# A change to a kernel

A Trainium2 kernel in Tile for eight cores. Each change is traced through the code before it is run; then its result is given, and at the end why.

## The inputs

From the reference program:

~~~python
D_MODEL = 1024
BATCH = 1
SEQ = 256
DEPTH = 2
HEAD_DIM = 64
A_GROUPS = 4
A_CHUNK = 128
A_GROUP_DIM = 128
A_WIDTH = A_GROUPS * A_GROUP_DIM
B_PATTERNS = ((128, 1), (512, 4), (2048, 16))
B_GROUPS = len(B_PATTERNS)
B_HEADS_PER_GROUP = 4
B_WIDTH = B_GROUPS * B_HEADS_PER_GROUP * HEAD_DIM
B_OUT = B_HEADS_PER_GROUP * HEAD_DIM
B_QBLOCK = 128
C_HEADS = 8
C_WIDTH = C_HEADS * HEAD_DIM
C_QBLOCK = 128
N_BRANCH = 3
SPLIT_A = 2 * A_WIDTH
SPLIT_B = SPLIT_A + 3 * B_WIDTH
SPLIT_C = SPLIT_B + 3 * C_WIDTH
IN_COLS = SPLIT_C + N_BRANCH * D_MODEL
D_FF = 2816
EPS = 1e-6
kernel_name = "hybrid_gated_gmlp_dilated_stickbreaking_block"
_first_inputs = setup_float32
_narrow_inputs = setup_float32
~~~

The reference program's inputs, by name, type and shape, before any split over the cores:

~~~text
x: bfloat16 [1, 256, 1024]
ffn1_pre_g: bfloat16 [2, 1024]
ffn1_wi: bfloat16 [2, 1024, 5632]
ffn1_wo: bfloat16 [2, 2816, 1024]
ffn1_post_g: bfloat16 [2, 1024]
mix_pre_g: bfloat16 [2, 1024]
w_in: bfloat16 [2, 1024, 7936]
a_ln_g: bfloat16 [2, 512]
a_ln_b: bfloat16 [2, 512]
a_ws: bfloat16 [2, 4, 128, 128]
a_bs: bfloat16 [2, 4, 128]
w_pa: bfloat16 [2, 512, 1024]
w_pb: bfloat16 [2, 256, 1024]
w_pc: bfloat16 [2, 512, 1024]
w_o: bfloat16 [2, 1024, 1024]
mix_post_g: bfloat16 [2, 1024]
ffn2_pre_g: bfloat16 [2, 1024]
ffn2_wi: bfloat16 [2, 1024, 5632]
ffn2_wo: bfloat16 [2, 2816, 1024]
ffn2_post_g: bfloat16 [2, 1024]
~~~

## The kernel

This version passes the check below. Lines that stand in the diff are not repeated here, as marked.

~~~python
from concourse import mybir, bass
BF = mybir.dt.bfloat16
F32 = mybir.dt.float32
I32 = mybir.dt.int32
ALU = mybir.AluOpType
ACT = mybir.ActivationFunctionType
AX = mybir.AxisListType
EPS = 1e-6
NEG = -1e30
SA, SB, SC = 1024, 3328, 4864
M8 = ("core_a", "core_b", "hbm")
def input_shard_spec():
    spec = {"x": (None, None, M8)}
    for g in ("ffn1_pre_g", "ffn1_post_g", "mix_pre_g", "mix_post_g", "ffn2_pre_g", "ffn2_post_g",
              "a_ln_g", "a_ln_b"):
        spec[g] = (None, M8)
    for w in ("ffn1_wo", "ffn2_wo", "w_pa", "w_pb", "w_pc", "w_o"):
        spec[w] = (None, None, M8)
    spec["a_ws"] = (None, ("core_a", "core_b"), None, None)
    spec["a_bs"] = (None, ("core_a", "core_b"), None)
    return spec
def kernel(tc, ins, outs):
    nc = tc.nc
    out = outs[0]
    pid = nc.partition_id()
    with tc.sbuf_pool(name="sb", bufs=1) as pool, tc.sbuf_pool(name="wk", bufs=2) as wk, \
            tc.psum_pool(name="ps", bufs=1) as pp:
        Body(tc, nc, ins, out, pid, pool, wk, pp).run()
class Body:
    def __init__(s, tc, nc, ins, out, pid, pool, wk, pp):
        s.tc, s.nc, s.ins, s.out, s.pid, s.pool, s.wk, s.pp = tc, nc, ins, out, pid, pool, wk, pp
        s.n = 0
        s.chunks = []
        s.gscr = s.T([1, 4], F32, "gscr")
    def T(s, shape, dt, name):
        return s.pool.tile(shape, dt, name=name)
    def W(s, shape, dt, tag):
        s.n += 1
        return s.wk.tile(shape, dt, name=f"{tag}_{s.n}", tag=tag, bufs=2 if tag in ("gs", "th", "pp", "aa", "xt", "xg", "xn", "V2", "Rc", "q", "gg") else 1)
    def bank(s, dt=F32):
        s.n += 1
        return s.pp.tile([128, 512 if dt == F32 else 1024], dt, name=f"bk_{s.n}", tag="bk", bufs=6)
    def load_ffn(s, l, f):
        nc, pid = s.nc, s.pid
        wi, wo = s.ins[f"ffn{f}_wi"], s.ins[f"ffn{f}_wo"]
        g = s.pool.tile([128, 8, 352], BF, name=f"wg{f}{l}", tag="wg", bufs=3)
        u = s.pool.tile([128, 8, 352], BF, name=f"wu{f}{l}", tag="wu", bufs=3)
        o = s.pool.tile([128, 8, 3, 128], BF, name=f"wo{f}{l}", tag="wo", bufs=3)
        def wic(dst, h, off):
            ks = slice(4 * h, 4 * h + 4)
            s.chunks.append(lambda: nc.sync.dma_start(out=dst[:, ks], in_=wi[l, 512 * h:512 * h + 512, bass.ds(pid * 352 + off, 352)].rearrange("(k p) c -> p k c", p=128)))
        for h in range(2):
            wic(g, h, 0)
            wic(u, h, 2816)
        wv = wo[l].rearrange("(r f) c -> f r c", r=8)
        def woc():
            for h in range(2):
                nc.sync.dma_start(out=o[:, 4 * h:4 * h + 4, 0:2], in_=wo[l].rearrange("(r f) c -> r f c", r=8)[4 * h:4 * h + 4, 0:256].rearrange("r (p j) c -> p r (j c)", j=2))
        s.chunks.append(woc)
        s.chunks.append(lambda: nc.sync.dma_start(out=o[0:96, :, 2], in_=wv[256:352]))
        return g, u, o
    def load_mix(s, l):
        nc, pid, ins = s.nc, s.pid, s.ins
        w = s.pool.tile([128, 8, 1280], BF, name=f"win{l}", tag="win", bufs=1)
        src = ins["w_in"]
        def col(dst, base, n):
            s.chunks.append(lambda: nc.sync.dma_start(out=w[:, :, dst:dst + n], in_=src[l, :, bass.ds(base, n)].rearrange("(k p) c -> p k c", p=128)))
        hd = (pid // 2) * 64
        col(576, pid * 64 + 512, 64)
        col(640, pid * 64 + (SB + 1024), 64)
        for g in range(3):
            col(704 + 64 * g, hd + (SA + 1536 + 256 * g), 64)
        col(256, hd + (SA + 512), 64)
        col(320, pid * 64 + SB, 64)
        col(384, hd + (SA + 768 + 512), 64)
        col(448, pid * 64 + (SB + 512), 64)
        col(0, hd + SA, 64)
        col(64, hd + (SA + 256), 64)
        col(128, hd + (SA + 768), 64)
        col(192, hd + (SA + 768 + 256), 64)
        col(512, pid * 64, 64)
        for g in range(3):
            col(896 + 128 * g, pid * 128 + (SC + 1024 * g), 128)
        wac = s.T([128, 8, 128], BF, f"wac{l}")
        s.chunks.append(lambda: nc.sync.dma_start(out=wac[64:128], in_=ins["w_pc"][l].rearrange("(r p) c -> p r c", p=64)))
        s.chunks.append(lambda: nc.sync.dma_start(out=wac[0:64], in_=ins["w_pa"][l].rearrange("(r p) c -> p r c", p=64)))
        wb = s.T([64, 4, 128], BF, f"wb{l}")
        s.chunks.append(lambda: nc.sync.dma_start(out=wb[:], in_=ins["w_pb"][l].rearrange("(r p) c -> p r c", p=64)))
        wo = s.T([128, 8, 128], BF, f"wom{l}")
        s.chunks.append(lambda: nc.sync.dma_start(out=wo[:], in_=ins["w_o"][l].rearrange("(r p) c -> p r c", p=128)))
        return w, wac, wb, wo
    def pump(s, n, gate=None):
        if not s.chunks:
            return
        if gate is not None:
            t = s.gscr[0:1, 0:1]
            if gate.dtype != F32:
                t = s.gscr[0:1, 0:1].bitcast(BF)[0:1, 0:1]
# ... lines 99 to 188 stand in the diff
            for f in (1, 2):
                names += [(f"a{f}{l}{j}", [128, 8, 256], BF, f"act{j}") for j in range(3)]
                names += [(f"s{f}{l}", [128, 8, 2], F32, None)]
                names += [(f"x{f}{l}", [128, 8, 256], BF, "x"), (f"r{f}{l}", [128, 8, 2], F32, None)]
            names += [(f"ln{l}", [128, 8, 4], F32, None), (f"a{l}", [64, 8, 256], BF, "ya"), (f"c{l}", [128, 8, 256], BF, "yc"),
                      (f"b{l}", [64, 8, 128], BF, "yb"), (f"m{l}", [128, 8, 256], BF, "mg"), (f"sm{l}", [128, 8, 2], F32, None),
                      (f"xm{l}", [128, 8, 256], BF, "x"), (f"rm{l}", [128, 8, 2], F32, None)]
        names = [n for n in names if n[0] not in ("x21", "r21")]
        names += [("s0", [128, 8, 2], F32, None), ("x0", [128, 8, 256], BF, "x")]
        names += [(f"o{t}", [128, 8, 128], BF, None) for t in range(2)]
        xo = {"x0": 0, "x10": 1, "xm0": 0, "x20": 1, "x11": 0, "xm1": 1}
        s.ex, bufs = {}, {}
        for i, (n, sh, dt, tag) in enumerate(names):
            tag = n if tag is None else (f"xg{xo[n]}" if tag == "x" else tag)
            if tag not in bufs:
                bufs[tag] = s.T(sh, dt, "r_" + tag)
            s.ex[n] = (i, bufs[tag])
        return len(names), [b[:] for b in bufs.values()]
    def send(s, name, src, lo=0, hi=None):
        i, buf = s.ex[name]
        o = buf[lo:hi] if hi is not None else buf[:]
        inc = s.cc.remote_dma_broadcast_einops(o, src, remote_sem=s.cc.sems[i], repeat="R p f -> S p R f")
        s.cc.wait_inc(s.cc.sems[i], inc, acquire=[buf[:]])
# ... lines 212 to 219 stand in the diff
        return o
    def finish_R(s, r):
        nc = s.nc
        ss = s.rsum(r, "ssr")
        s.V2 = s.W([128, 2], F32, "V2")
# ... lines 225 to 230 stand in the diff
        s.Rb = s.W([128, 256], F32, "Rb")
        nc.scalar.copy(s.Rb[:], b[:, 0:256])
    def xg_send(s, name, xg):
        nc = s.nc
        xt = s.W([128, 256], BF, "xt")
# ... lines 236 to 264 stand in the diff
                nc.gpsimd.tensor_tensor(out=xp[:, t], in0=s.x[:, t], in1=s.pre[:, i + 1], op=ALU.mult)
        c4 = s.W([128, 2], F32, "c4")
        if epsV2:
            nc.vector.tensor_scalar(out=c4[:], in0=s.V2[:], scalar1=4 * EPS, scalar2=None, op0=ALU.mult)
        else:
            nc.vector.memset(c4[:], 4 * EPS)
        for t in range(2):
            if not last:
                nc.vector.tensor_tensor(out=ygn[:, t], in0=y[t], in1=s.pn[:, i], op=ALU.mult)
# ... lines 274 to 279 stand in the diff
        nc.gpsimd.tensor_tensor(out=q[:], in0=v1[:], in1=s.mh[:], op=ALU.pow)
        xn = s.W([128, 2, 128], BF if last else F32, "xfin" if last else "xn")
        def do_xn():
            for t in range(2):
                nc.vector.scalar_tensor_tensor(out=xn[:, t], in0=yg[:, t], scalar=q[:, t:t + 1], in1=s.x[:, t], op0=ALU.mult, op1=ALU.add)
        if last:
            for t in range(2):
                nc.vector.scalar_tensor_tensor(out=xn[:, t], in0=yg[:, t], scalar=q[:, t:t + 1], in1=s.x[:, t], op0=ALU.mult, op1=ALU.add)
                O = s.send(f"o{t}", xn[:, t])
                nc.sync.dma_start(out=s.out[0, 128 * t:128 * t + 128, :].rearrange("p (r d) -> p r d", r=8), in_=O[:])
            return None
        st2 = s.T([128, 2], F32, f"st2_{sname}")
        xg = s.W([128, 2, 128], BF, "xg")
        def do_xg():
# ... lines 294 to 309 stand in the diff
    def ffn(s, l, f, X, W, pumps):
        nc = s.nc
        wg, wu, wo = W
        s.pump(pumps[0], X[0:1, 0, 0:1])
        acts = []
        for j in range(3):
            m = 128 if j < 2 else 96
            cs = slice(j, 256, 2) if j < 2 else slice(256, 352)
# ... lines 318 to 323 stand in the diff
            nc.vector.tensor_tensor(out=gs[0:m], in0=bg[0:m, 0:256], in1=s.Rb[0:m], op=ALU.mult)
            th = s.W([128, 256], F32, "th")
            nc.scalar.activation(th[0:m], gs[0:m], ACT.Tanh, scale=0.5)
            p = s.W([128, 256], F32, "pp")
            nc.vector.scalar_tensor_tensor(out=p[0:m], in0=th[0:m], scalar=1.0, in1=gs[0:m], op0=ALU.add, op1=ALU.mult)
# ... lines 329 to 335 stand in the diff
        for j in range(3):
            m = 128 if j < 2 else 96
            for t in range(2):
# ... lines 339 to 345 stand in the diff
        s.pump(pumps[0], X[0:1, 0, 0:1])
        def proj(m, c0):
            b = s.bank()
            for k in range(8):
                nc.tensor.matmul(b[0:m, 0:256], lhsT=w[:, k, c0:c0 + m], rhs=X[:, k, :], start=(k == 0), stop=(k == 7))
# ... lines 351 to 362 stand in the diff
        x2 = s.W([128, 2, 64], F32, "vx2")
        nc.scalar.activation(x2[:], av[:], ACT.Square)
        wv = s.W([128, 2, 64], F32, "vw")
        nc.vector.tensor_scalar(out=wv[:], in0=x2[:], scalar1=0.044715, scalar2=1.0, op0=ALU.mult, op1=ALU.add)
        iv = s.W([128, 2, 64], F32, "vi")
        nc.vector.tensor_tensor(out=iv[:], in0=wv[:], in1=av[:], op=ALU.mult)
        tv = s.W([128, 2, 64], F32, "vth")
# ... lines 370 to 385 stand in the diff
        nc.tensor.matmul(zc[:, 128:256], lhsT=t2[64:128, 128:256], rhs=t3[64:128, 255:127:-1], start=True, stop=False)
        nc.tensor.matmul(zc[:, 128:256], lhsT=s.idb[:], rhs=s.mc[:], start=False, stop=True)
        nc.tensor.matmul(zc[:, 256:384], lhsT=t2[64:128, 128:256], rhs=t3[64:128, 127::-1], start=True, stop=True)
        b1 = proj(128, 128)
        th = s.W([128, 384], F32, "cth")
        nc.scalar.activation(th[:], zc[:, 0:384], ACT.Tanh, scale=1.0 / 16)
        qo = bass.ds(s.qoff, 128)
        nc.vector.tensor_tensor(out=t2[0:64, 0:128], in0=b2[0:64, qo], in1=s.Rb[0:64, qo], op=ALU.mult)
        t0 = s.W([128, 128], BF, "t0")
        nc.vector.tensor_tensor(out=t0[:], in0=b0[:, qo], in1=s.Rb[:, qo], op=ALU.mult)
        u = s.W([128, 384], F32, "cu")
        nc.vector.tensor_scalar(out=u[:], in0=th[:], scalar1=-0.5, scalar2=0.5, op0=ALU.mult, op1=ALU.add)
        t1 = s.W([128, 256], BF, "t1")
        nc.vector.tensor_tensor(out=t1[:], in0=b1[:, 0:256], in1=s.Rb[:], op=ALU.mult)
        bu = proj(64, 512)
        s.n += 1
        sb = s.pp.tile([128, 1024], F32, name=f"sb{s.n}", tag="sc", bufs=1)
        order = (0, 2, 1)
        for i, g in enumerate(order):
            qt, kt = (t0, t1) if g < 2 else (t2, t3)
            p0 = 64 if g == 1 else 0
            nc.tensor.matmul(sb[:, 256 * i:256 * i + 256], lhsT=qt[p0:p0 + 64, 0:128], rhs=kt[p0:p0 + 64, :], start=True, stop=False)
            nc.tensor.matmul(sb[:, 256 * i:256 * i + 256], lhsT=s.idb[:], rhs=s.bm[:, g], start=False, stop=True)
        bg = [proj(128, 896)]
# ... lines 410 to 415 stand in the diff
        nc.vector.tensor_scalar(out=nm[:], in0=mx[:], scalar1=-0.125, scalar2=None, op0=ALU.mult)
# ... lines 417 to 447 stand in the diff
            for i in range(3):
                ii = 3 * h + i
                nc.tensor.matmul(bt[:, 128 * i:128 * i + 128], lhsT=pe[:, 128 * ii:128 * ii + 128], rhs=dgb[:], start=True, stop=True)
            if h == 0:
# ... lines 452 to 525 stand in the diff
        W = {}
        W["f1", 0] = s.load_ffn(0, 1)
        W["m", 0] = s.load_mix(0)
        W["f2", 0] = s.load_ffn(0, 2)
        W["f1", 1] = s.load_ffn(1, 1)
        P = PUMPS
# ... lines 532 to 538 stand in the diff
            W["m", 1] = s.load_mix(1)
            W["f2", 1] = s.load_ffn(1, 2)
            X = s.ffn(0, 2, X, W["f2", 0], P[2])
            X = s.ffn(1, 1, X, W["f1", 1], P[3])
# ... lines 543 to 546 stand in the diff
~~~

## The check

Each version is built for the chip and then run in the instruction-level simulator with its race detector on. The run must end, and the outputs must be finite and agree with the reference within bounds. A version can fail by a data race, a semaphore race, a deadlock, NaN or inf, wrong values, a read of memory that it has not written, or a refusal by the build. The simulator fills memory that was never written with NaN and refuses most reads of bytes that still belong to an earlier tile. Tile gives a tile its slot at its first write; tiles of one tag take their slots in the order in which the code first writes them, while other ready work may be reordered; a deadlock over slots is found when the kernel is built. The race detector takes semaphore waits and drains, with what follows from them, as order. Queue order serves between TensorE's matmuls and transposes, except in the row-tile case below; on another engine it does not order a compute instruction's write after an earlier compute instruction's read, whatever the distance. It also counts as data races, when nothing orders them, two engines on one PSUM bank and 32-partition quadrant, reads included; two matmuls from different row tiles of one tiling mode into one bank and quadrant; and two Pool instructions in which different Q7 cores both read or both write the same 16 partitions, the cores being counted from each operand's start partition. A wait on an engine's compute instruction covers its earlier compute instructions. Most reads of SBUF or PSUM bytes last written under another tensor's name are refused, padding included.

## Change 1, to the kernel above

~~~diff
--- before.py
+++ after.py
@@ -99,90 +99,107 @@
             s.nc.sync.dma_start(out=t, in_=gate)
         for _ in range(min(n, len(s.chunks))):
             s.chunks.pop(0)()
+    GN = ("ffn1_pre_g", "mix_pre_g", "ffn2_pre_g", "ffn1_post_g", "mix_post_g", "ffn2_post_g")
     def setup(s):
         nc, ins = s.nc, s.ins
+        nc.scalar.preload_act_table_set("exp_and_others")
         s.x = s.T([128, 2, 128], F32, "x0")
         xin = s.T([128, 2, 128], BF, "xin")
-        nc.scalar.dma_start(out=xin[:], in_=ins["x"][0].rearrange("(t p) d -> p t d", p=128))
-        gr = s.T([1, 6, 2, 128], BF, "gr")
-        gn = ("ffn1_pre_g", "mix_pre_g", "ffn2_pre_g", "ffn1_post_g", "mix_post_g", "ffn2_post_g")
-        for i, g in enumerate(gn):
-            nc.scalar.dma_start(out=gr[:, i], in_=ins[g][:, :].rearrange("(o l) c -> o l c", o=1))
+        nc.sync.dma_start(out=xin[:], in_=ins["x"][0].rearrange("(t p) d -> p t d", p=128))
+        s.gr = s.T([1, 6, 2, 128], BF, "gr")
+        for i, g in enumerate(s.GN):
+            nc.scalar.dma_start(out=s.gr[:, i], in_=ins[g][:, :].rearrange("(o l) c -> o l c", o=1))
+        s.pump(4)
         s.onesb = s.T([128, 128], BF, "onesb")
         nc.vector.memset(s.onesb[:], 1.0)
         s.onesf = s.T([128, 128], F32, "onesf")
         nc.vector.memset(s.onesf[:], 1.0)
+        s.zer = s.T([128, 384], F32, "zer")
+        nc.vector.memset(s.zer[:], 0.0)
+        s.zb = s.T([128, 512], BF, "zb")
+        nc.vector.memset(s.zb[:], 0.0)
+        s.mh = s.T([128, 2], F32, "mh")
+        nc.vector.memset(s.mh[:], -0.5)
         s.idf = s.T([128, 128], F32, "idf")
         nc.gpsimd.affine_select(out=s.idf[:], in_=s.onesf[:], pattern=[[-1, 128]], compare_op=ALU.is_equal, fill=0.0, base=0, channel_multiplier=1)
         s.idb = s.T([128, 128], BF, "idb")
         nc.vector.tensor_copy(s.idb[:], s.idf[:])
-        s.mh = s.T([128, 2], F32, "mh")
-        nc.vector.memset(s.mh[:], -0.5)
+        s.lb2 = s.T([2, 2, 64], BF, "lb2")
+        nc.vector.memset(s.lb2[:], 1.0)
+        s.mc = s.T([128, 128], BF, "mc")
+        dl = s.W([128, 384], I32, "cth")
+        nc.gpsimd.iota(dl[:], pattern=[[-1, 384]], base=128, channel_multiplier=1)
+        bm = s.W([128, 3, 384], BF, "gt")
+        nc.gpsimd.affine_select(out=bm[:, 0], in_=s.zer[:], pattern=[[1, 384]], compare_op=ALU.is_ge, fill=NEG, base=0, channel_multiplier=-1)
+        for g, d in ((1, 4), (2, 16)):
+            md = s.W([128, 384], I32, "cu" if g == 1 else "pc")
+            nc.vector.tensor_scalar(out=md[:], in0=dl[:], scalar1=d - 1, scalar2=None, op0=ALU.bitwise_and)
+            nc.vector.tensor_scalar(out=bm[:, g], in0=md[:], scalar1=0, scalar2=NEG, op0=ALU.not_equal, op1=ALU.mult)
+        s.bc = s.W([128, 3, 384], BF, "m1")
+        for g in range(3):
+            nc.gpsimd.affine_select(out=s.bc[:, g], in_=bm[:, g], pattern=[[-1, 384]], compare_op=ALU.is_ge, fill=NEG, base=128, channel_multiplier=1)
+        nc.gpsimd.affine_select(out=s.mc[:], in_=s.zer[:, 0:128], pattern=[[1, 128]], compare_op=ALU.is_gt, fill=NEG, base=-127, channel_multiplier=1)
         s.pre, s.post, s.pn = (s.T([128, 6, 128], F32, n) for n in ("pre", "post", "pn"))
-        for h in range(3):
-            b = s.bank()
-            nc.tensor.matmul(b[:, 0:512], lhsT=s.onesb[0:1, :], rhs=gr[0:1, 2 * h:2 * h + 2].rearrange("o i l c -> o (i l c)"), start=True, stop=True)
-            for i in range(2):
-                for l in range(2):
-                    g = 2 * h + i
-                    dst = (s.pre if g < 3 else s.post)[:, 3 * l + g % 3, :]
-                    src = b[:, 256 * i + 128 * l:256 * i + 128 * l + 128]
-                    if g in (3, 5):
-                        nc.scalar.mul(dst, src, 0.5)
-                    else:
-                        nc.scalar.copy(dst, src)
+        s.gain_rows(0)
         nc.vector.tensor_copy(s.x[:], xin[:])
-    def setup2(s):
+    def gain_rows(s, g):
+        nc = s.nc
+        b = s.bank()
+        nc.tensor.matmul(b[:, 0:256], lhsT=s.onesb[0:1, :], rhs=s.gr[0:1, g].rearrange("o l c -> o (l c)"), start=True, stop=True)
+        for l in range(2):
+            dst = (s.pre if g < 3 else s.post)[:, 3 * l + g % 3, :]
+            if g in (3, 5):
+                nc.scalar.mul(dst, b[:, 128 * l:128 * l + 128], 0.5)
+            else:
+                nc.scalar.copy(dst, b[:, 128 * l:128 * l + 128])
+    def setup2a(s):
         nc, ins = s.nc, s.ins
-        for i in range(5):
-            nc.gpsimd.tensor_tensor(out=s.pn[:, i], in0=s.post[:, i], in1=s.pre[:, i + 1], op=ALU.mult)
-        gl = s.T([2, 64], BF, "gl")
-        nc.scalar.dma_start(out=gl[:], in_=ins["a_ln_g"][:, :])
+        s.gl = s.T([2, 64], BF, "gl")
+        nc.scalar.dma_start(out=s.gl[:], in_=ins["a_ln_g"][:, :])
         s.ws = s.T([128, 2, 128], BF, "ws")
         nc.scalar.dma_start(out=s.ws[:], in_=ins["a_ws"][:, 0].rearrange("l t q -> t l q"))
-        s.lb2 = s.T([2, 2, 64], BF, "lb2")
-        nc.gpsimd.memset(s.lb2[:], 1.0)
         nc.scalar.dma_start(out=s.lb2[0:1], in_=ins["a_ln_b"][:, :].rearrange("(o l) c -> o l c", o=1))
         s.wb2 = s.T([2, 2, 128], BF, "wb2")
         nc.scalar.dma_start(out=s.wb2[1:2], in_=ins["a_bs"][:, 0].rearrange("(o l) c -> o l c", o=1))
-        s.mc = s.T([128, 128], BF, "mc")
-        zer = s.T([128, 384], F32, "zer")
-        s.zer = zer
-        nc.gpsimd.memset(zer[:], 0.0)
-        nc.gpsimd.affine_select(out=s.mc[:], in_=zer[:, 0:128], pattern=[[1, 128]], compare_op=ALU.is_gt, fill=NEG, base=-127, channel_multiplier=1)
+        s.bm = s.T([128, 3, 256], BF, "bmx")
+        s.qoff = (nc.vector.partition_id() % 2) * 128
+        nc.vector.tensor_copy(s.bm[:], s.bc[:, :, bass.ds(128 - s.qoff, 256)])
+        for g in (3, 1, 4, 2, 5):
+            s.gain_rows(g)
+        for i in range(5):
+            nc.vector.tensor_tensor(out=s.pn[:, i], in0=s.post[:, i], in1=s.pre[:, i + 1], op=ALU.mult)
+    def setup2b(s):
+        nc = s.nc
         b = s.bank(BF)
-        nc.tensor.transpose(b[0:64, 0:2], gl[:], s.idb[0:2, 0:2])
+        nc.tensor.transpose(b[0:64, 0:2], s.gl[:], s.idb[0:2, 0:2])
         s.lg = s.T([64, 2], F32, "lg")
         nc.vector.tensor_copy(s.lg[:], b[0:64, 0:2])
-        dl = s.W([128, 384], I32, "cth")
-        nc.gpsimd.iota(dl[:], pattern=[[-1, 384]], base=128, channel_multiplier=1)
-        bm = s.W([128, 3, 384], BF, "gt")
-        nc.gpsimd.affine_select(out=bm[:, 0], in_=zer[:], pattern=[[1, 384]], compare_op=ALU.is_ge, fill=NEG, base=0, channel_multiplier=-1)
-        for g, d in ((1, 4), (2, 16)):
-            md = s.W([128, 384], I32, "cu")
-            nc.vector.tensor_scalar(out=md[:], in0=dl[:], scalar1=d - 1, scalar2=None, op0=ALU.bitwise_and)
-            nc.vector.tensor_scalar(out=bm[:, g], in0=md[:], scalar1=0, scalar2=NEG, op0=ALU.not_equal, op1=ALU.mult)
-        s.bm = s.T([128, 3, 256], BF, "bmx")
-        bc = s.W([128, 3, 384], BF, "m1")
-        for g in range(3):
-            nc.gpsimd.affine_select(out=bc[:, g], in_=bm[:, g], pattern=[[-1, 384]], compare_op=ALU.is_ge, fill=NEG, base=128, channel_multiplier=1)
-        s.qoff = (nc.vector.partition_id() % 2) * 128
-        nc.vector.tensor_copy(s.bm[:], bc[:, :, bass.ds(128 - s.qoff, 256)])
         s.wT = s.T([128, 2, 128], BF, "wT")
         s.ab = s.T([64, 2, 256], F32, "ab")
+        wm = s.T([128, 2, 128], BF, "wm")
         for l in range(2):
-            wm = s.T([128, 128], BF, f"wm{l}")
-            nc.gpsimd.affine_select(out=wm[:], in_=s.ws[:, l], pattern=[[-1, 128]], compare_op=ALU.is_ge, fill=0.0, base=0, channel_multiplier=1)
-            b = s.bank(BF)
-            nc.tensor.transpose(b[:, 0:128], wm[:], s.idb[:])
-            nc.vector.tensor_copy(s.wT[:, l], b[:, 0:128])
-            b = s.bank()
-            nc.tensor.matmul(b[0:1, 0:128], lhsT=s.onesb[:, 0:1], rhs=s.wT[:, l], start=True, stop=True)
-            nc.vector.tensor_copy(s.wb2[0:1, l], b[0:1, 0:128])
-            b = s.bank()
-            nc.tensor.matmul(b[0:64, 0:128], lhsT=s.lb2[:, l], rhs=s.wb2[:, l], start=True, stop=True)
-            for t in range(2):
-                nc.scalar.copy(s.ab[:, l, 128 * t:128 * t + 128], b[0:64, 0:128])
+            nc.gpsimd.affine_select(out=wm[:, l], in_=s.ws[:, l], pattern=[[-1, 128]], compare_op=ALU.is_ge, fill=0.0, base=0, channel_multiplier=1)
+        b = s.bank(BF)
+        for l in range(2):
+            nc.tensor.transpose(b[:, 128 * l:128 * l + 128], wm[:, l], s.idb[:])
+        nc.vector.tensor_copy(s.wT[:], b[:, 0:256])
+        b = s.bank()
+        nc.tensor.matmul(b[0:1, 0:256], lhsT=s.onesb[:, 0:1], rhs=s.wT[:], start=True, stop=True)
+        nc.vector.tensor_copy(s.wb2[0:1], b[0:1, 0:256])
+        b = s.bank()
+        for l in range(2):
+            nc.tensor.matmul(b[0:64, 128 * l:128 * l + 128], lhsT=s.lb2[:, l], rhs=s.wb2[:, l], start=True, stop=True)
+        for l in range(2):
+            for t in range(2):
+                nc.scalar.copy(s.ab[:, l, 128 * t:128 * t + 128], b[0:64, 128 * l:128 * l + 128])
+    def warm(s, n, ev):
+        nc = s.nc
+        b = s.bank()
+        for _ in range(n):
+            if ev.dtype == F32:
+                nc.tensor.matmul(b[0:2, 0:128], lhsT=ev, rhs=s.idf[:], start=True, stop=True)
+            else:
+                nc.tensor.matmul(b[:, 0:512], lhsT=ev, rhs=s.zb[:], start=True, stop=True)
     def make_exchanges(s):
         names = []
         for l in range(2):
@@ -212,8 +229,9 @@
         return buf
     def sq_cols(s, src, dst):
         for t in range(2):
-            sq = s.W([128, 128], F32, f"sqs{t}")
+            sq = s.W([128, 128], BF, f"sqs{t}")
             s.nc.scalar.activation(sq[:], src[t], ACT.Square, accum_out=dst[:, t:t + 1])
+        return sq
     def rsum(s, r, tag, n=2):
         o = s.W([128, n], F32, tag)
         s.nc.vector.tensor_reduce(out=o[:], in_=r[:].rearrange("p r f -> p f r"), axis=AX.X, op=ALU.add)
@@ -225,6 +243,8 @@
         nc.vector.tensor_scalar(out=s.V2[:], in0=ss[:], scalar1=1.0 / 1024, scalar2=EPS, op0=ALU.mult, op1=ALU.add)
         s.Rc = s.W([128, 2], F32, "Rc")
         nc.gpsimd.tensor_tensor(out=s.Rc[:], in0=s.V2[:], in1=s.mh[:], op=ALU.pow)
+    def bcast_R(s):
+        nc = s.nc
         b = s.bank()
         for t in range(2):
             nc.tensor.matmul(b[:, 128 * t:128 * t + 128], lhsT=s.Rc[:, t:t + 1].to_broadcast([128, 128]), rhs=s.idf[:], start=True, stop=True)
@@ -236,29 +256,31 @@
         b = s.bank()
         for t in range(2):
             nc.tensor.matmul(b[:, 128 * t:128 * t + 128], lhsT=xg[t], rhs=s.idb[:], start=True, stop=True)
-        nc.vector.tensor_copy(xt[:], b[:, 0:256])
+        nc.vector.tensor_copy(xt[:, 0:128], b[:, 0:128])
+        nc.scalar.copy(xt[:, 128:256], b[:, 128:256])
         s.last_xt = xt
         return s.send(name, xt[:])
     def start(s):
         nc = s.nc
+        xg = s.W([128, 2, 128], BF, "xg")
+        for t in range(2):
+            nc.vector.tensor_tensor(out=xg[:, t], in0=s.x[:, t], in1=s.pre[:, 0], op=ALU.mult)
+        X = s.xg_send("x0", [xg[:, t] for t in range(2)])
         st = s.T([128, 2], F32, "st0")
         s.sq_cols([s.x[:, t] for t in range(2)], st)
-        xg = s.W([128, 2, 128], BF, "xg")
-        for t in range(2):
-            nc.vector.tensor_tensor(out=xg[:, t], in0=s.x[:, t], in1=s.pre[:, 0], op=ALU.mult)
-        X = s.xg_send("x0", [xg[:, t] for t in range(2)])
         r = s.send("s0", st[:])
-        s.pump(2, s.last_xt[0:1, 0:1])
-        s.setup2()
+        s.pump(3, s.last_xt[0:1, 0:1])
+        s.setup2a()
         s.finish_R(r)
         return X
-    def residual(s, y, i, names, epsV2, r_first):
+    def residual(s, y, i, names, epsV2, rp):
         nc = s.nc
         sname, xname, rname = names
         last = i == 5
         st = s.T([128, 2], F32, f"st_{sname}")
-        s.sq_cols(y, st)
+        sq = s.sq_cols(y, st)
         r = s.send(sname, st[:])
+        s.warm(4, sq[:])
         yg, ygn, xp = (s.W([128, 2, 128], F32, n) for n in ("yg", "ygn", "xp"))
         if not last:
             for t in range(2):
@@ -274,6 +296,8 @@
         for t in range(2):
             nc.vector.tensor_tensor(out=yg[:, t], in0=y[t], in1=s.post[:, i], op=ALU.mult)
         sm = s.rsum(r, "sm")
+        s.warm(3, sm[:])
+        s.pump(rp, sm[0:1, 0:1])
         v1 = s.W([128, 2], F32, "v1")
         nc.vector.scalar_tensor_tensor(out=v1[:], in0=sm[:], scalar=1.0 / 1024, in1=c4[:], op0=ALU.mult, op1=ALU.add)
         q = s.W([128, 2], F32, "q")
@@ -294,16 +318,11 @@
             for t in range(2):
                 nc.vector.scalar_tensor_tensor(out=xg[:, t], in0=ygn[:, t], scalar=q[:, t:t + 1], in1=xp[:, t], op0=ALU.mult, op1=ALU.add)
             return s.xg_send(xname, [xg[:, t] for t in range(2)])
-        if r_first:
-            do_xn()
-            s.sq_cols([xn[:, t] for t in range(2)], st2)
-            rr = s.send(rname, st2[:])
-            X = do_xg()
-        else:
-            X = do_xg()
-            do_xn()
-            s.sq_cols([xn[:, t] for t in range(2)], st2)
-            rr = s.send(rname, st2[:])
+        X = do_xg()
+        s.warm(5, s.last_xt[:, 128:256])
+        do_xn()
+        s.sq_cols([xn[:, t] for t in range(2)], st2)
+        rr = s.send(rname, st2[:])
         s.x = xn
         s.finish_R(rr)
         return X
@@ -318,6 +337,8 @@
             bg, bu = s.bank(), s.bank()
             for k in range(8):
                 nc.tensor.matmul(bg[0:m, 0:256], lhsT=wg[:, k, cs], rhs=X[:, k, :], start=(k == 0), stop=(k == 7))
+            if j == 0:
+                s.bcast_R()
             for k in range(8):
                 nc.tensor.matmul(bu[0:m, 0:256], lhsT=wu[:, k, cs], rhs=X[:, k, :], start=(k == 0), stop=(k == 7))
             gs = s.W([128, 256], F32, "gs")
@@ -329,7 +350,9 @@
             a = s.W([128, 256], BF, "aa")
             nc.vector.tensor_tensor(out=a[0:m], in0=p[0:m], in1=bu[0:m, 0:256], op=ALU.mult)
             acts.append(s.send(f"a{f}{l}{j}", a[0:m], 0, m))
-            s.pump(pumps[1 + j], a[0:1, 0:1])
+            s.pump(pumps[1 + j], acts[j][0:1, 0, 0:1])
+        if l == 0 and f == 1:
+            s.setup2b()
         s.n += 1
         yt = s.pp.tile([128, 1024], F32, name=f"y{s.n}", tag="sc", bufs=1)
         y = [yt[:, 0:128], yt[:, 512:640]]
@@ -339,7 +362,7 @@
                 for r in range(8):
                     nc.tensor.matmul(y[t], lhsT=acts[j][0:m, r, 128 * t:128 * t + 128], rhs=wo[0:m, r, j, :], start=(j == 0 and r == 0), stop=(j == 2 and r == 7))
         i = 3 * l + (0 if f == 1 else 2)
-        return s.residual(y, i, (f"s{f}{l}", f"x{f}{l}", f"r{f}{l}"), True, f == 1)
+        return s.residual(y, i, (f"s{f}{l}", f"x{f}{l}", f"r{f}{l}"), True, pumps[4])
     def mixer(s, l, X, W, pumps):
         nc = s.nc
         w, wac, wb, wo = W
@@ -351,12 +374,14 @@
             return b
         vt = s.W([128, 2, 256], BF, "vt")
         av = s.W([128, 2, 64], F32, "av")
+        bv = []
         for t in range(2):
             b = s.bank()
             for k in range(8):
                 nc.tensor.matmul(b[:, 0:320], lhsT=X[:, k, 128 * t:128 * t + 128], rhs=w[:, k, 576:896], start=(k == 0), stop=(k == 7))
             nc.scalar.activation(av[:, t], b[:, 0:64], ACT.Copy, scale=s.Rc[:, t:t + 1])
-            nc.scalar.activation(vt[:, t], b[:, 64:320], ACT.Copy, scale=s.Rc[:, t:t + 1])
+            bv.append(b)
+        s.bcast_R()
         b2 = proj(128, 256)
         b3 = proj(128, 384)
         b0 = proj(128, 0)
@@ -370,16 +395,18 @@
         nc.scalar.activation(tv[:], iv[:], ACT.Tanh, scale=0.7978845608028654)
         v2 = s.W([128, 2, 64], F32, "v2")
         lst = s.T([128, 4], F32, f"lst{l}")
+        nc.vector.scalar_tensor_tensor(out=v2[:], in0=tv[:], scalar=1.0, in1=av[:], op0=ALU.add, op1=ALU.mult)
+        vq = s.W([128, 64], F32, "vq")
+        for t in range(2):
+            nc.scalar.activation(vq[:], v2[:, t], ACT.Square, accum_out=lst[:, 2 + t:3 + t])
+        nc.vector.tensor_reduce(out=lst[:, 0:2], in_=v2[:], axis=AX.X, op=ALU.add)
+        lr = s.send(f"ln{l}", lst[:])
         t2 = s.W([128, 256], BF, "t2")
         nc.vector.tensor_tensor(out=t2[64:128], in0=b2[64:128, 0:256], in1=s.Rb[64:128], op=ALU.mult)
-        nc.vector.scalar_tensor_tensor(out=v2[:], in0=tv[:], scalar=1.0, in1=av[:], op0=ALU.add, op1=ALU.mult)
-        nc.vector.tensor_reduce(out=lst[:, 0:2], in_=v2[:], axis=AX.X, op=ALU.add)
-        vq = s.W([128, 64], F32, "vq")
-        for t in range(2):
-            nc.scalar.activation(vq[:], v2[:, t], ACT.Square, accum_out=lst[:, 2 + t:3 + t])
-        lr = s.send(f"ln{l}", lst[:])
         t3 = s.W([128, 256], BF, "t3")
         nc.vector.tensor_tensor(out=t3[:], in0=b3[:, 0:256], in1=s.Rb[:], op=ALU.mult)
+        for t in range(2):
+            nc.scalar.activation(vt[:, t], bv[t][:, 64:320], ACT.Copy, scale=s.Rc[:, t:t + 1])
         zc = s.bank()
         nc.tensor.matmul(zc[:, 0:128], lhsT=t2[64:128, 0:128], rhs=t3[64:128, 127::-1], start=True, stop=False)
         nc.tensor.matmul(zc[:, 0:128], lhsT=s.idb[:], rhs=s.mc[:], start=False, stop=True)
@@ -410,6 +437,22 @@
         pc = s.W([128, 386], F32, "pc")
         nc.gpsimd.memset(pc[:], 1.0)
         nc.vector.tensor_tensor_scan(out=pc[:, 130:386], data0=u[:, 128:384], data1=s.zer[:, 0:256], initial=1.0, op0=ALU.mult, op1=ALU.add)
+        ls = s.rsum(lr, "ls", 4)
+        s.pump(pumps[1], ls[0:1, 0:1])
+        nc.vector.tensor_tensor_scan(out=pc[:, 1:129], data0=u[:, 0:128], data1=s.zer[:, 0:128], initial=1.0, op0=ALU.mult, op1=ALU.add)
+        mm = s.W([128, 4], F32, "mm")
+        nc.vector.tensor_scalar(out=mm[:], in0=ls[:], scalar1=1.0 / 512, scalar2=None, op0=ALU.mult)
+        msq = s.W([128, 2], F32, "msq")
+        nc.vector.tensor_tensor(out=msq[:], in0=mm[:, 0:2], in1=mm[:, 0:2], op=ALU.mult)
+        ca = s.W([128, 384], BF, "ca")
+        nc.vector.tensor_tensor(out=ca[:, 383:127:-1], in0=pc[:, 129:385], in1=pc[:, 130:386], op=ALU.subtract)
+        var = s.W([128, 2], F32, "var")
+        nc.vector.scalar_tensor_tensor(out=var[:], in0=mm[:, 2:4], scalar=4 * EPS, in1=msq[:], op0=ALU.add, op1=ALU.subtract)
+        nc.vector.tensor_tensor(out=ca[:, 127::-1], in0=pc[:, 0:128], in1=pc[:, 1:129], op=ALU.subtract)
+        var2 = s.W([128, 2], F32, "var2")
+        nc.vector.tensor_scalar(out=var2[:], in0=var[:], scalar1=4 * EPS, scalar2=None, op0=ALU.max)
+        rl = s.W([128, 2], F32, "rl")
+        nc.gpsimd.tensor_tensor(out=rl[:], in0=var2[:], in1=s.mh[:], op=ALU.pow)
         mx = s.W([128, 1], F32, "mx")
         nc.vector.tensor_reduce(out=mx[:], in_=sb[:, 0:768], axis=AX.X, op=ALU.max)
         nm = s.W([128, 1], F32, "nm")
@@ -417,31 +460,32 @@
         pe = s.W([128, 768], BF, "pe")
         sm = s.W([128, 1], F32, "bsum")
         nc.scalar.activation(pe[:], sb[:, 0:768], ACT.Exp, scale=0.125, bias=nm[:, 0:1], accum_out=sm[:, 0:1])
-        nc.vector.tensor_tensor_scan(out=pc[:, 1:129], data0=u[:, 0:128], data1=s.zer[:, 0:128], initial=1.0, op0=ALU.mult, op1=ALU.add)
-        ls = s.rsum(lr, "ls", 4)
-        mm = s.W([128, 4], F32, "mm")
-        nc.vector.tensor_scalar(out=mm[:], in0=ls[:], scalar1=1.0 / 512, scalar2=None, op0=ALU.mult)
-        msq = s.W([128, 2], F32, "msq")
-        nc.vector.tensor_tensor(out=msq[:], in0=mm[:, 0:2], in1=mm[:, 0:2], op=ALU.mult)
-        var = s.W([128, 2], F32, "var")
-        nc.vector.scalar_tensor_tensor(out=var[:], in0=mm[:, 2:4], scalar=4 * EPS, in1=msq[:], op0=ALU.add, op1=ALU.subtract)
-        var2 = s.W([128, 2], F32, "var2")
-        nc.vector.tensor_scalar(out=var2[:], in0=var[:], scalar1=4 * EPS, scalar2=None, op0=ALU.max)
-        rl = s.W([128, 2], F32, "rl")
-        nc.gpsimd.tensor_tensor(out=rl[:], in0=var2[:], in1=s.mh[:], op=ALU.pow)
-        ca = s.W([128, 384], BF, "ca")
-        nc.vector.tensor_tensor(out=ca[:, 127::-1], in0=pc[:, 0:128], in1=pc[:, 1:129], op=ALU.subtract)
-        nc.vector.tensor_tensor(out=ca[:, 383:127:-1], in0=pc[:, 129:385], in1=pc[:, 130:386], op=ALU.subtract)
         bt = s.bank(BF)
         for i in range(3):
             nc.tensor.transpose(bt[:, 128 * i:128 * i + 128], ca[:, 128 * i:128 * i + 128], s.idb[:])
         bg.append(proj(128, 1024))
+        cat = s.W([128, 384], BF, "cat")
+        nc.vector.tensor_copy(cat[:], bt[:, 0:384])
+        ur = s.W([64, 256], F32, "ur")
+        nc.vector.tensor_tensor(out=ur[:], in0=bu[0:64, 0:256], in1=s.Rb[0:64], op=ALU.mult)
+        ux = s.W([64, 256], F32, "ux")
+        nc.scalar.activation(ux[:], ur[:], ACT.Square)
         ri = s.W([128, 1], F32, "ri")
         nc.vector.reciprocal(ri[:], sm[:])
         dgb = s.W([128, 128], BF, "dgb")
         nc.vector.tensor_scalar(out=dgb[:], in0=s.idf[:], scalar1=ri[:, 0:1], scalar2=None, op0=ALU.mult)
-        cat = s.W([128, 384], BF, "cat")
-        nc.scalar.copy(cat[:], bt[:, 0:384])
+        payc = s.T([128, 256], BF, f"payc{l}")
+        yc = s.bank()
+        nc.tensor.matmul(yc[0:64, 0:128], lhsT=vt[:, 0, 0:64], rhs=cat[:, 0:128], start=True, stop=True)
+        nc.tensor.matmul(yc[0:64, 128:256], lhsT=vt[:, 0, 0:64], rhs=cat[:, 128:256], start=True, stop=False)
+        nc.tensor.matmul(yc[0:64, 128:256], lhsT=vt[:, 1, 0:64], rhs=cat[:, 256:384], start=False, stop=True)
+        nc.scalar.copy(payc[64:128], yc[0:64, 0:256])
+        YC = s.send(f"c{l}", payc[64:128], 64, 128)
+        vn = s.W([128, 2, 64], BF, "vn")
+        sv = s.bank()
+        for t in range(2):
+            nc.vector.tensor_scalar(out=vn[:, t], in0=v2[:, t], scalar1=mm[:, t:t + 1], scalar2=rl[:, t:t + 1], op0=ALU.subtract, op1=ALU.mult)
+            nc.tensor.matmul(sv[0:64, 128 * t:128 * t + 128], lhsT=vn[:, t], rhs=s.wT[:, l], start=True, stop=True)
         pt = s.W([128, 768], BF, "pt")
         for h in range(2):
             bt = s.bank()
@@ -452,74 +496,60 @@
                 nc.vector.tensor_copy(pt[:, 0:384], bt[:, 0:384])
             else:
                 nc.scalar.copy(pt[:, 384:768], bt[:, 0:384])
-        payc = s.T([128, 256], BF, f"payc{l}")
-        yc = s.bank()
-        nc.tensor.matmul(yc[0:64, 0:128], lhsT=vt[:, 0, 0:64], rhs=cat[:, 0:128], start=True, stop=True)
-        nc.tensor.matmul(yc[0:64, 128:256], lhsT=vt[:, 0, 0:64], rhs=cat[:, 128:256], start=True, stop=False)
-        nc.tensor.matmul(yc[0:64, 128:256], lhsT=vt[:, 1, 0:64], rhs=cat[:, 256:384], start=False, stop=True)
-        nc.scalar.copy(payc[64:128], yc[0:64, 0:256])
-        YC = s.send(f"c{l}", payc[64:128], 64, 128)
-        vn = s.W([128, 2, 64], BF, "vn")
-        sv = s.bank()
-        for t in range(2):
-            nc.vector.tensor_scalar(out=vn[:, t], in0=v2[:, t], scalar1=mm[:, t:t + 1], scalar2=rl[:, t:t + 1], op0=ALU.subtract, op1=ALU.mult)
-            nc.tensor.matmul(sv[0:64, 128 * t:128 * t + 128], lhsT=vn[:, t], rhs=s.wT[:, l], start=True, stop=True)
-        yb = s.bank()
-        for gi, g in enumerate(order):
-            for t in range(2):
-                i = 2 * gi + t
-                nc.tensor.matmul(yb[0:64, 0:128], lhsT=vt[:, t, 64 + 64 * g:128 + 64 * g], rhs=pt[:, 128 * i:128 * i + 128], start=(i == 0), stop=(i == 5))
-        pb = s.T([64, 128], BF, f"pb{l}")
-        nc.scalar.copy(pb[:], yb[0:64, 0:128])
-        YB = s.send(f"b{l}", pb[:])
-        ur = s.W([64, 256], F32, "ur")
-        nc.vector.tensor_tensor(out=ur[:], in0=bu[0:64, 0:256], in1=s.Rb[0:64], op=ALU.mult)
-        ux = s.W([64, 256], F32, "ux")
-        nc.scalar.activation(ux[:], ur[:], ACT.Square)
         uw = s.W([64, 256], F32, "uw")
         nc.vector.tensor_scalar(out=uw[:], in0=ux[:], scalar1=0.044715, scalar2=1.0, op0=ALU.mult, op1=ALU.add)
         ui = s.W([64, 256], F32, "ui")
         nc.vector.tensor_tensor(out=ui[:], in0=uw[:], in1=ur[:], op=ALU.mult)
         ut = s.W([64, 256], F32, "ut")
         nc.scalar.activation(ut[:], ui[:], ACT.Tanh, scale=0.7978845608028654)
+        a1 = s.W([64, 256], F32, "a1")
+        nc.vector.scalar_tensor_tensor(out=a1[:], in0=sv[0:64, 0:256], scalar=s.lg[:, l:l + 1], in1=s.ab[:, l], op0=ALU.mult, op1=ALU.add)
         u2 = s.W([64, 256], F32, "u2")
         nc.vector.scalar_tensor_tensor(out=u2[:], in0=ut[:], scalar=1.0, in1=ur[:], op0=ALU.add, op1=ALU.mult)
-        a1 = s.W([64, 256], F32, "a1")
-        nc.vector.scalar_tensor_tensor(out=a1[:], in0=sv[0:64, 0:256], scalar=s.lg[:, l:l + 1], in1=s.ab[:, l], op0=ALU.mult, op1=ALU.add)
         paya = s.T([64, 256], BF, f"paya{l}")
         nc.vector.scalar_tensor_tensor(out=paya[:], in0=a1[:], scalar=0.5, in1=u2[:], op0=ALU.mult, op1=ALU.mult)
         YA = s.send(f"a{l}", paya[:])
+        yb = s.bank()
+        for gi, g in enumerate(order):
+            for t in range(2):
+                i = 2 * gi + t
+                nc.tensor.matmul(yb[0:64, 0:128], lhsT=vt[:, t, 64 + 64 * g:128 + 64 * g], rhs=pt[:, 128 * i:128 * i + 128], start=(i == 0), stop=(i == 5))
+        pb = s.T([64, 128], BF, f"pb{l}")
+        nc.scalar.copy(pb[:], yb[0:64, 0:128])
+        YB = s.send(f"b{l}", pb[:])
         bg.append(proj(128, 1152))
         gt = s.W([128, 3, 256], F32, "gt")
         for g in range(3):
             gg = s.W([128, 256], F32, "gg")
             nc.vector.tensor_tensor(out=gg[:], in0=bg[g][:, 0:256], in1=s.Rb[:], op=ALU.mult)
             nc.scalar.activation(gt[:, g], gg[:], ACT.Tanh, scale=0.5)
-        s.pump(pumps[1], gt[0:1, 0, 0:1])
+        s.pump(pumps[2], YB[0:1, 0, 0:1])
+        s.warm(2, vt[:, 0, 0:128])
         pC, pB, pA = s.bank(), s.bank(), s.bank()
         for r in range(8):
             nc.tensor.matmul(pC[:, 0:256], lhsT=wac[64:128, r, :], rhs=YC[64:128, r, :], start=(r == 0), stop=(r == 7))
+        for r in range(8):
+            nc.tensor.matmul(pA[:, 0:256], lhsT=wac[0:64, r, :], rhs=YA[:, r, :], start=(r == 0), stop=(r == 7))
         for h in range(4):
             nc.tensor.matmul(pB[:, 0:256], lhsT=wb[:, h, :], rhs=YB[:, 2 * h:2 * h + 2, :], start=(h == 0), stop=(h == 3))
-        for r in range(8):
-            nc.tensor.matmul(pA[:, 0:256], lhsT=wac[0:64, r, :], rhs=YA[:, r, :], start=(r == 0), stop=(r == 7))
         m1 = s.W([128, 3, 256], F32, "m1")
         nc.vector.scalar_tensor_tensor(out=m1[:, 0], in0=gt[:, 2], scalar=1.0, in1=pC[:, 0:256], op0=ALU.add, op1=ALU.mult)
-        nc.vector.scalar_tensor_tensor(out=m1[:, 1], in0=gt[:, 1], scalar=1.0, in1=pB[:, 0:256], op0=ALU.add, op1=ALU.mult)
+        nc.vector.scalar_tensor_tensor(out=m1[:, 1], in0=gt[:, 0], scalar=1.0, in1=pA[:, 0:256], op0=ALU.add, op1=ALU.mult)
         m2 = s.W([128, 256], F32, "m2")
         nc.vector.tensor_tensor(out=m2[:], in0=m1[:, 0], in1=m1[:, 1], op=ALU.add)
-        nc.vector.scalar_tensor_tensor(out=m1[:, 2], in0=gt[:, 0], scalar=1.0, in1=pA[:, 0:256], op0=ALU.add, op1=ALU.mult)
+        nc.vector.scalar_tensor_tensor(out=m1[:, 2], in0=gt[:, 1], scalar=1.0, in1=pB[:, 0:256], op0=ALU.add, op1=ALU.mult)
         m3 = s.W([128, 256], BF, "m3")
         nc.vector.tensor_tensor(out=m3[:], in0=m2[:], in1=m1[:, 2], op=ALU.add)
         MG = s.send(f"m{l}", m3[:])
-        s.pump(pumps[2], m3[0:1, 0:1])
+        s.pump(pumps[3], MG[0:1, 0, 0:1])
+        s.warm(6, m3[:, 0:128])
         s.n += 1
         yt = s.pp.tile([128, 1024], F32, name=f"y{s.n}", tag="sc", bufs=1)
         y = [yt[:, 0:128], yt[:, 512:640]]
         for t in range(2):
             for r in range(8):
                 nc.tensor.matmul(y[t], lhsT=MG[:, r, 128 * t:128 * t + 128], rhs=wo[:, r, :], start=(r == 0), stop=(r == 7))
-        return s.residual(y, 3 * l + 1, (f"sm{l}", f"xm{l}", f"rm{l}"), False, False)
+        return s.residual(y, 3 * l + 1, (f"sm{l}", f"xm{l}", f"rm{l}"), False, pumps[4])
     def run(s):
         n, bufs = s.make_exchanges()
         G = [list(range(8))]
@@ -532,7 +562,6 @@
         with s.tc.collective(replica_groups=G, shared_outs=bufs, sems=n) as cc, s.tc.manual_schedule():
             s.cc = cc
             s.setup()
-            s.pump(4)
             X = s.start()
             X = s.ffn(0, 1, X, W["f1", 0], P[0])
             X = s.mixer(0, X, W["m", 0], P[1])
@@ -543,4 +572,4 @@
             X = s.mixer(1, X, W["m", 1], P[4])
             s.pump(99)
             X = s.ffn(1, 2, X, W["f2", 1], P[5])
-PUMPS = ((3, 3, 3, 9), (20, 2, 2), (5, 3, 3, 4), (5, 3, 3, 8), (10, 2, 2), (0, 0, 0, 0))
+PUMPS = ((1, 2, 2, 3, 2), (6, 5, 1, 1, 2), (3, 1, 0, 1, 2), (3, 1, 0, 1, 2), (6, 5, 1, 1, 2), (0, 0, 0, 0, 0))
~~~

### Trace

1. Hunks in order, without judgement.
   - `setup`: adds `preload_act_table_set`; moves the `xin` load to the sync queue; adds `s.pump(4)`, `zer` and `zb` ([128,512] BF); moves the masks here, through tags `cth`, `gt`, `cu`, `pc`, `m1`. `gain_rows(g)` uses one bank per gain.
   - `setup2` becomes `setup2a` (in `start`) and `setup2b` (in the first `ffn`). `warm` issues matmuls into a bank that nobody reads.
   - `sq_cols`: BF scratch, returned to the caller.
   - `finish_R` is split; `bcast_R` writes `Rb` later.
   - `xg_send`: the bank is evacuated by VectorE and ScalarE. `start`: order changed, `pump(3)`.
   - `residual`: parameter `rp`, a pump gated on `sm`, warms, one fixed order.
   - `ffn`: `bcast_R` at j == 0, pumps gated on `acts[j]`.
   - `mixer`: `vt` evacuated later; LN statistics, one of the two scans, `yc`, `sv`, `ur` moved; five pumps.
   - `run`: the outer `s.pump(4)` is removed; `PUMPS` is rewritten.

2. Setup tiles. `bm` (tag `gt`) is written at g = 0 by `affine_select` and at g = 1, 2 by `tensor_scalar`; `s.bc` reads it and is itself read in `setup2a`. The next users, `gt` and `m1` in the mixer, come later in code. `md` now takes tag `pc` for g = 2; the mixer's `pc` is filled whole by `memset(pc[:], 1.0)` before its scans. Each reader follows a writer under the same name. `lb2` is filled with ones before its row 0 is loaded, and `wb2` row 1 is loaded by DMA while row 0 comes from `tensor_copy(s.wb2[0:1], b[0:1, 0:256])`. Both rows are written before the `ab` matmul.

3. Is the shape of that copy a problem? It pairs [1,2,128] with [1,256], and `tensor_copy(s.wT[:], b[:, 0:256])` pairs [128,2,128] with [128,256]. Element counts agree at 256 per partition. Whether the builder demands equal ranks is not shown by any printed line, so this remains a small open risk and decides nothing.

4. Gains: `pre` index 0 comes from `gain_rows(0)`, at l = 0, before `start` reads `s.pre[:, 0]`. The remaining five g values run in `setup2a` before the `pn` products. Each row of `pre` and `post` is `3*l + g%3`, so the six calls cover both arrays. Closed.

5. `warm`: with BF, `lhsT=ev` [128,128] and `zb` [128,512] fill 512 fp32 values, one bank exactly. With F32, `sm` [128,2] gives an output on two partitions and 128 columns. `vt[:, 0, 0:128]`, `m3[:, 0:128]` and `last_xt[:, 128:256]` are BF and written before. Each matmul has start=True and nobody reads the result. No fault.

6. `xg_send`: does VectorE on columns 0:128 collide with ScalarE on 128:256 of the same bank? The Trainium skill's PSUM page says that even two reads collide in one bank and quadrant. Tile orders same-bank pairs of two engines within one tensor, so the two copies are serialized.

7. Bank slots in the mixer, six of tag `bk`. Before `zc` the tiles written are two `bv`, `bcast_R`'s bank, `b2`, `b3`, `b0`: six. `zc` needs a freed one: `bcast_R`'s is freed by `scalar.copy(s.Rb...)`, both `bv` by the `vt` activations that now stand before `zc`, and `b3` by `t3`. Later, `bg[0]`, `bg[1]`, `yc`, `sv` and the two `bt` are at most six, and `ur` has released `bu` before `yc`, `sv` and the two `bt`. No cycle appears. At the end `gg` releases the three `bg` banks before `warm(2, ...)` and `pC`, `pA`, `pB`.

8. `bcast_R` in `ffn` comes after `bg`'s matmuls and before `gs` reads `s.Rb`. In the mixer it stands before `t2`, the first `Rb` reader. `av` and `vt` use `s.Rc`, from `finish_R`. Order holds.

9. The pump schedule must issue each weight DMA, in code order, before the first matmul on those columns. Chunk counts: `load_ffn` appends 4 `wic`, `woc` and the 96-row piece, 6 in all. `load_mix` appends 17 `col` chunks: 576, 640, three from 704 (5); 256, 320, 384, 448 (9); 0, 64, 128, 192 (13); 512 (14); three from 896 (17). Four more for `wac` (two), `wb`, `wo` make 21. The queue starts as f1/0 (6), m/0 (21), f2/0 (6), f1/1 (6): 39. After mixer 0, m/1 (21) and f2/1 (6) are appended.

10. First trips. `setup` pumps 4, `start` 3: total 7, so f1/0 is complete before `ffn(0, 1)`. P[0] = (1, 2, 2, 3, 2), the last through `rp`: 8, 10, 12, 15, 17. Mixer 0 pumps 6 on entry: 23 = 6 + 17, exactly all `col` chunks of m/0. `pumps[1]` = 5 gives 28, which covers `wac`, `wb`, `wo` (27) before `pC`. Then 29, 30, 32. Layer 0's mixer is served.

11. Middle trips. `ffn(0, 2)` enters with 32 and pumps 3: 35, past the 33 that end f2/0. Then 36, 36, 37, 39: f1/1 complete. `ffn(1, 1)` with P[3] = (3, 1, 0, 1, 2): 42, 43, 43, 44, 46. So 7 chunks of m/1 are out.

12. Last mixer. P[4] = (6, 5, 1, 1, 2). Entry pumps 6: 52 − 39 = 13 chunks of m/1. These are the columns up to `col(192, ...)`. Chunk 14, `col(512, pid * 64, 64)`, and the three from 896 are still in `s.chunks`. Is another pump placed before their use? The next one is `s.pump(pumps[1], ls[0:1, 0:1])`, after `ls = s.rsum(lr, "ls", 4)`. Before it, in code, stand `bu = proj(64, 512)` and `bg = [proj(128, 896)]`. `proj` reads `w[:, k, c0:c0 + m]`, so `bu` reads `w[:, k, 512:576]` of `win1` while no instruction has written those bytes.

13. Could the missing DMA be ordered ahead anyway? The lambda has not been called when the matmul is traced, so Tile sees the read before any write of that region; the later DMA becomes a write after the read. `win` has bufs=1, so these bytes last belonged to `win0`. Reading them under `win1` is refused. The same holds for 896:1024. The diff and the printed lines together include every pump call: setup, start, five per `ffn`, five per `mixer`, and `pump(99)`, which comes only after mixer 1.

14. Was the old table sufficient? Old `setup`/`start` gave 6 and P[0] 18; the 20 on entry to mixer 0 drained all 39. Then (5, 3, 3, 4) and (5, 3, 3, 8) offer 34 for the 27 new chunks, so everything was loaded before mixer 1. The new table repeats mixer 0's numbers for layer 1, where 11 chunks should already be out but only 7 are: four short.

15. Weighing: banks, gains, masks and the split `Rb` close. The rank mismatch of step 3 is merely open. The missing `w` columns in mixer 1 are independent of scheduling. The forecast is a refused read of bytes of `win1` that it never wrote, at `bu = proj(64, 512)` in layer 1.

Verdict before the run: it reads memory that it has not written, or goes out of bounds (chance of passing: 3 in 100).

### Result

The version failed with a data race.

~~~text
concourse.bass_interp.WorkerRaceCondition: Worker process crashed during simulation: 2 (exit code 1), 3 (exit code 1), 4 (exit code 1), 5 (exit code 1), 6 (exit code 1), 7 (exit code 1), 8 (exit code 1)
Worker 2 raised bass_rust.RaceCondition: Multi-core race on r_act0_111: prior op issued by core 1, current op issued by core 0 (detected on core 1)
WRITE(r_act0_111) without proper synchronization with prior op READ(r_act0_111) that updates DMAHW4_88 to 128, but this WRITE only waited on DMAHW4_88 >= 112. The prior op is SDMA packets on HWDGE queue of SP (qSPDynamicHW) engines 0 (#50 on engine 0).
Prior Instruction I-961 :  SP DMACopy wait:S[DMAHW0_88]>=128 out=[dt.bfloat16@gscr_110_set:[[8, 1], [1, 1]]] in=[dt.bfloat16@r_act0_111_set:[[2048, 1], [1, 1]]] queue=qSPDynamicHW mode=Copy oob_is_err=True cce_op=AluOpType.bypass single_packet=False ant_dge_precooked=False  update:S[DMAHW4_88]+=16 layer=timed_kernel
Current Instruction I-1176 :  PL RemoteDMABroadcastHostgenTriggerAnt wait:S[DVE_88]>=130 out=[dt.bfloat16@r_act0_111_set:[[2048, 128], [1, 2048]]] in=[dt.bfloat16@aa_207_1174_set:[[256, 128], [1, 256]]] contiguous_bytes=512 remote_sem=121 remote_sem_name=collective_20_88 local_sem_update=SyncUpdate(sync_type='semaphore', id=158, ant_name='DMAHOSTGEN3_88', update_mode='sem-add-imm', update_value=16, update_reg=None) src_stride_d=0 src_stride_i=262144 src_stride_j=0 dst_stride_s=512 dst_stride_i=262144 dst_stride_j=0 dim_i=128 dim_j=1 dst_shared=False cce=0 cce_dtype=0 replica_group_size=8 port_ [cut]
Prior Instruction Traceback:
File "kernel.py", line 28, in kernel
Body(tc, nc, ins, out, pid, pool, wk, pp).run()
File "kernel.py", line 570, in run
X = s.ffn(0, 2, X, W["f2", 0], P[2])
File "kernel.py", line 353, in ffn
s.pump(pumps[1 + j], acts[j][0:1, 0, 0:1])
File "kernel.py", line 99, in pump
s.nc.sync.dma_start(out=t, in_=gate)
Curren
~~~

## Trying a fix

Core 1's one-element gate DMA reads `r_act0` in `ffn(0, 2)`; core 0's broadcast of `aa_207` rewrites it, knowing only `DMAHW4_88 >= 112`, not 128. `acts[j][0:1, 0, 0:1]` set it off. Core 1's last sends before `ffn(1, 1)` need f2/0, complete at chunk 33, issued before that gate. A weight DMA that SP issues after waiting for the gate, and that core 1 awaits before its send, would cover the read; none is. `X`, `YB` and `MG` gates have such loads before any rewrite. The traceback is cut. The gate must read memory no peer writes: `a`, which Tile guards locally. Waiting for the gate before a send would instead tie exchanges to prefetch. Step 12's separate gap remains: mixer 1 enters with 46 chunks and 56 complete the columns of `win1`, so its first pump becomes 10.

~~~diff
--- before.py
+++ after.py
@@ -351,5 +351,5 @@
             nc.vector.tensor_tensor(out=a[0:m], in0=p[0:m], in1=bu[0:m, 0:256], op=ALU.mult)
             acts.append(s.send(f"a{f}{l}{j}", a[0:m], 0, m))
-            s.pump(pumps[1 + j], acts[j][0:1, 0, 0:1])
+            s.pump(pumps[1 + j], a[0:1, 0:1])
         if l == 0 and f == 1:
             s.setup2b()
@@ -573,3 +573,3 @@
             s.pump(99)
             X = s.ffn(1, 2, X, W["f2", 1], P[5])
-PUMPS = ((1, 2, 2, 3, 2), (6, 5, 1, 1, 2), (3, 1, 0, 1, 2), (3, 1, 0, 1, 2), (6, 5, 1, 1, 2), (0, 0, 0, 0, 0))
+PUMPS = ((1, 2, 2, 3, 2), (6, 5, 1, 1, 2), (3, 1, 0, 1, 2), (3, 1, 0, 1, 2), (10, 5, 1, 1, 2), (0, 0, 0, 0, 0))
~~~

With `a` as gate, no SP read of `r_act0`, `r_act1` or `r_act2` remains for a peer to overtake. The entry pump of 10 brings the total to 56, all 17 columns of `win1`; the next 5 reach 61 and cover the output weights ending at 60. No tile is added. The main risk is an `X`, `YB` or `MG` gate whose later weight load gives less order than counted, or a value fault in the reordered mixer. Passing is likely. Chance of passing: 79 in 100.

The patched version passed the check.

The run confirms that a local gate and an entry pump of 10 suffice together; neither was tried alone, and the patched version was not run on a chip. It cures the race. It gives up pacing by peer arrival at the `acts[j]` gates of the three `ffn` calls that still have chunks queued, though the message names only a gate of `ffn(0, 2)`; in `ffn(1, 2)`, after `pump(99)`, `s.chunks` is empty and no gate is issued. The `X`, `YB` and `MG` gates still read receive buffers and rest on later weight loads, so a changed `PUMPS` could expose them.

## Why change 1 failed

`acquire=` in `s.cc.wait_inc` makes only this core's own accesses wait. A peer may rewrite a receive buffer only after something that it waited for follows the end of the read. The matmul reads of `acts` lead to the statistics sent; the gate copy led to nothing sent in time. Before the change the gate read local `a`. Separately, a tile's bytes must be written under its own name before a matmul reads them.

On a chip only the checker objects: the raced element goes into `gscr`, whose value no printed line uses in a result.

The trace in hindsight. Step 1 lists "pumps gated on `acts[j]`", but no later step visits that read. Steps 9 to 12 treat pumps only as chunk counts and leave out the DMA `s.nc.sync.dma_start(out=t, in_=gate)`. Its source was not checked for a writer on another core. The tags `act{j}` in `make_exchanges`, shared by all four FFN calls, and a gate feeding only `gscr` would have raised the question. Asked for `YB`, `MG` and `X` too, it is answered there by weight loads that SP issues after waiting for the gate and that are used before the rewrite. After the `acts[j]` gates of `ffn(0, 2)` only loads for later stages follow.

The count in steps 9 to 12 holds on recount: 46 chunks are out before the last mixer and 52 after its entry, so 13 of `win1`'s 17 column chunks are issued before `bu = proj(64, 512)`. No run showed that second fault, because the race came in an earlier stage and stopped the simulation. The patched version pumps 10 at that entry, which makes 56 and completes the columns. Step 15 erred in ranking it as the first failure.

To carry over. When a change adds a local read, by DMA or by an engine, of a buffer that peers fill by broadcast and reuse, check that something each peer waits for before its next send into that buffer follows that read's completion. A scratch copy that feeds no send gives peers no such order by itself.
